# A change to a kernel

A Trainium2 kernel in raw Bass. Each change is traced through the code before it is run; then its result is given, and at the end why.

## The inputs

From the reference program:

~~~python
D_MODEL = 1024
BATCH = 1
SEQ = 256
DEPTH = 2
N_META = 16
N_HEADS = 16
N_KV_HEADS = 4
HEAD_DIM = 64
GROUP = N_HEADS // N_KV_HEADS
WINDOW = 128
BLOCK = 128
ATTN_SCALE = 1.0 / math.sqrt(HEAD_DIM)
Q_DIM = N_HEADS * HEAD_DIM
KV_DIM = N_KV_HEADS * HEAD_DIM
QKV_DIM = Q_DIM + 2 * KV_DIM
NEG_INF = -1e30
NUM_BUCKETS = 32
MAX_EXACT = NUM_BUCKETS // 2
MAX_DISTANCE = 128
RWKV_HEAD = 64
RWKV_HEADS = D_MODEL // RWKV_HEAD
D_DECAY_LORA = 64
D_AAA_LORA = 64
D_GATE_LORA = 160
GN_EPS = 64e-5
D_FF = int(round(8 * D_MODEL / 3 / 256)) * 256
N_EXPERTS = 8
TOP_K = 2
D_FF_EXPERT = 7 * D_MODEL // 2
ALPHA = (2 * DEPTH) ** 0.25
BETA = (8 * DEPTH) ** -0.25
LN_EPS = 1e-5
N_ATTN = (DEPTH + 1) // 2
N_RWKV = DEPTH // 2
kernel_name = "hybrid_swa_sink_rwkv7_moe_deepnorm"
~~~

The reference program's inputs, by name, type and shape:

~~~text
x: float32 [1, 256, 1024]
meta_tokens: float32 [16, 1024]
rel_bias: float32 [32, 16]
ln_mix_g: float32 [2, 1024]
ln_mix_b: float32 [2, 1024]
ln_ffn_g: float32 [2, 1024]
ln_ffn_b: float32 [2, 1024]
attn_w_qkv: float32 [1, 1024, 1536]
attn_b_qkv: float32 [1, 1536]
attn_sinks: float32 [1, 16]
attn_w_o: float32 [1, 1024, 1024]
rwkv_mu: float32 [1, 6, 1024]
rwkv_w0: float32 [1, 1024]
rwkv_w1: float32 [1, 1024, 64]
rwkv_w2: float32 [1, 64, 1024]
rwkv_a0: float32 [1, 1024]
rwkv_a1: float32 [1, 1024, 64]
rwkv_a2: float32 [1, 64, 1024]
rwkv_g1: float32 [1, 1024, 160]
rwkv_g2: float32 [1, 160, 1024]
rwkv_k_k: float32 [1, 1024]
rwkv_k_a: float32 [1, 1024]
rwkv_r_k: float32 [1, 16, 64]
rwkv_w_rkv: float32 [1, 3, 1024, 1024]
rwkv_lnx_g: float32 [1, 1024]
rwkv_lnx_b: float32 [1, 1024]
rwkv_w_o: float32 [1, 1024, 1024]
ffn_w_gu: float32 [1, 1024, 5632]
ffn_w_down: float32 [1, 2816, 1024]
moe_router: float32 [1, 1024, 8]
moe_w_gu: float32 [1, 8, 1024, 7168]
moe_w_down: float32 [1, 8, 3584, 1024]
~~~

## The kernel

This version passes the check below. Parts that the changes do not touch are left out, as marked.

~~~python
from contextlib import ExitStack
import numpy as np
import concourse.bass as bass
from concourse import mybir
from concourse.alu_op_type import AluOpType as ALU
F32, I32 = mybir.dt.float32, mybir.dt.int32
F32R = mybir.dt.float32r
ACT = mybir.ActivationFunctionType
AX = mybir.AxisListType
P = 128
D = 1024
KC = D // P
N_META, SEQ = 16, 256
T = N_META + SEQ
HEADS, KV_HEADS, HD = 16, 4, 64
WINDOW = 128
D_FF, D_FFE, EXPERTS = 2816, 3584, 8
FT, FTE = D_FF // P, D_FFE // P
ALPHA = 4 ** 0.25
LN_EPS, GN_EPS = 1e-5, 64e-5
DECAY = float(np.exp(-0.5))
NEG = -1e30
TILES = 16
SLOTS = 7
SL_QK, SL_V, SL_WO = 0, 5, 6
SL_GU = SL_WO + 4
SL_DN = SL_GU + FT
SL_RKV = SL_DN + FT * KC // TILES
SL_O2 = SL_RKV + 12
# ... lines 30 to 32 left out
Q_TILES = [(0, 96, 96), (96, 96, 192), (192, 80, 272)]
KN_AT = [0, 96, 288]
KN_ALL = 560
Q_MAX = 96
LINE = 2 * T - 1
CH = 64
N_CH = -(-T // CH)
LEVELS = [2, 4, 8, 16, 32]
VECS = ["g0", "b0", "g1", "b1", "g2", "b2", "g3", "b3", "mu_r", "mu_k", "mu_v", "mu_w", "mu_a", "mu_g",
        "w0", "a0", "k_k", "k_a", "r_k", "lnx_g", "lnx_b", "b_q"]
VCOL = {n: KC * i for i, n in enumerate(VECS)}
VCOL["b_k"] = KC * len(VECS)
N_VEC = KC * len(VECS) + 2
def recurrence_order():
    def halves(names, c, i=0):
        return [(x, c, i, g) for x in names for g in range(2)]
    parts = {}
    for c in range(N_CH):
# ... lines 51 to 53 left out
        for i in range(len(levels_of(c))):
            parts["level", c, i] = (halves(["u"], c, i) + [(x, c, i, g) for g in range(2) for x in ("tu", "tut")],
                                    halves(["otm", "um", "t+"], c, i))
# ... lines 57 to 66 stand in the diff
        while state or ahead:
            if state:
# ... lines 69 to 73 left out
    return order, {x: n + 1 for n, x in enumerate(pe)}, {x: n + 1 for n, x in enumerate(dve)}
def tokens_of(c):
# ... lines 76 to 82 stand in the diff
CAP = 96
TOKENS = T - N_META
# ... lines 85 to 90 left out
LN_READY = 10
ARENA = 28800
SPARE = 2432
# ... lines 94 to 96 left out
MASKS = ["low2", "low2T", "upper_eq", "upper"] + [f"off{b}" for b in LEVELS] + ["eye64"]
def build(nc, A, OUT):
    ctx = ExitStack()
    with ctx:
        def sb(name, shape, dtype=F32):
            return ctx.enter_context(nc.sbuf_tensor(name, shape, dtype))
        def sem(name):
            return ctx.enter_context(nc.semaphore(name))
        ring = sb("ring", [P, SLOTS, TILES * P])
        h = sb("h", [P, KC, T])
        with nc.sbuf_tensor("z", [P, KC, T], F32) as z, nc.sbuf_tensor("sq", [P, KC, T], F32) as sq:
            pass
        z_r, sq_r = sb("z_rounded", [P, KC, T], F32R), sb("sq_rounded", [P, KC, T], F32R)
        rstd = sb("rstd", [P, T])
        eye = sb("eye", [P, P])
        ones_d = sb("ones_d", [P, P])
        same_head = sb("same_head", [P, P])
        mean_head = sb("mean_head", [P, P])
        vec = sb("vec", [P, N_VEC])
        wc = sb("wc", [P, KC, N_CH])
        flag = ctx.enter_context(nc.sbuf_tensor("flag", [P, 1], I32))
        with nc.sbuf_tensor("arena", [P, ARENA], F32) as arena, nc.sbuf_tensor("spare", [P, SPARE], F32) as spare:
            pass
        def rounded(name, start, shape):
            with ExitStack() as place:
                if start:
# ... lines 123 to 129 stand in the diff
            v = memory[:, start:start + n]
            if len(shape) == 1:
                return v
            names = "abcd"[:len(shape)]
            return v.rearrange(f"p ({' '.join(names)}) -> p {' '.join(names)}", **dict(zip(names, shape)))
        masks = carve(0, len(MASKS), CH, memory=spare)
        to_head = carve(len(MASKS) * CH, KC, HEADS, memory=spare)
        from_head = carve(len(MASKS) * CH + KC * HEADS, KC, P, memory=spare)[0:HEADS]
        def columns_of(l):
            return slice(N_META if l == 3 else 0, T)
        def v_of(name, m):
            return vec[:, VCOL[name] + m:VCOL[name] + m + 1]
        def v_all(name, n=T):
            return vec[:, VCOL[name]:VCOL[name] + KC].unsqueeze(2).broadcast_to([P, KC, n])
        qk = carve(0, 10, T)
        vn = carve(2720, 3, 256)
        bias = carve(3488, HEADS * KN_ALL)
        sb_ = carve(12448, 2, 2, T + 1)
        pr = carve(13540, 2, 2, T + 1)
        prT = carve(14632, 2, 2, 3, 96)
        o_hi = rounded("o_hi", 15784, [P, KC, T])
        o_lo = rounded("o_lo", 15784 + KC * T, [P, KC, T])
        line = carve(17960, 2 * LINE)
# ... lines 153 to 173 left out
        r_ = carve(0, KC, T)
        k_ = carve(2176, KC, T)
        v_ = carve(4352, KC, T)
        kk = carve(6528, KC, T)
        a_ = carve(8704, KC, T)
# ... lines 179 to 194 stand in the diff
        b_ra, k_ra, bk_nat = pair[0:2], pair[2:4], pair[4:6]
        mrb, ltm = [x[:, 0] for x in b_ra], [x[:, 1] for x in b_ra]
# ... lines 197 to 225 left out
        before = next_of(EXPERTS, EXPERTS)
# ... lines 227 to 241 left out
        hi_free, slab_used = sem("rounded_weights_used"), sem("slab_multiplied")
# ... lines 243 to 245 left out
        mix_hi_set, mix_split = sem("mix_rounded"), sem("mix_split")
# ... lines 247 to 251 left out
        x_hi_ps, x_lo_ps = sem("gathered_hi_in_psum"), sem("gathered_lo_in_psum")
        x_hi_kept, x_lo_kept = sem("gathered_hi_kept"), sem("gathered_lo_kept")
# ... lines 254 to 260 stand in the diff
        s_line_out = sem("bias_line_stored")
        s_bias = [sem(f"bias{t}_loaded") for t in range(len(Q_TILES))]
        s_ones = sem("ones_row_set")
        qkv_kept = sem("qkv_kept")
# ... lines 265 to 272 left out
        ln_dve = [sem(f"ln{i}_vector_steps") for i in range(4)]
        ln_act = [sem(f"ln{i}_scalar_steps") for i in range(4)]
# ... lines 275 to 281 stand in the diff
        gn_dve, gn_act, gn_pe = sem("gn_vector_steps"), sem("gn_scalar_steps"), sem("gn_sums")
# ... lines 283 to 320 left out
        def _(pool):
            pool.dma_start(bv[0:1, :], A["b_v"]).then_inc(s_bv, 16)
            pool.dma_start(sinks[:, :], A["sinks"].broadcast_to([P, HEADS])).then_inc(s_sinks, 16)
            pool.dma_start(vec[:, :], A["vecs"]).then_inc(s_const, 16)
            pool.dma_start(eye[:, :], A["squares"][:, 0:P]).then_inc(s_const, 16)
            pool.dma_start(ones_d[:, :], A["squares"][:, P:2 * P]).then_inc(s_const, 16)
            pool.dma_start(same_head[:, :], A["squares"][:, 2 * P:3 * P]).then_inc(s_const, 16)
            pool.dma_start(mean_head[:, :], A["squares"][:, 3 * P:4 * P]).then_inc(s_const, 16)
            pool.dma_start(masks[:, :, :], A["masks"]).then_inc(s_const, 16)
            pool.dma_start(to_head[:, :, :], A["to_head"]).then_inc(s_const, 16)
# ... lines 331 to 349 stand in the diff
            pool.dma_start(places, A["places"][:, 0:PASSES * CAP + P]).then_inc(s_router, 16)
            pool.dma_start(ones[:, :], A["places"][:, PASSES * CAP + P:]).then_inc(s_router, 16)
        @block.tensor
        def _(pe):
            def products(n, b, width, pieces, tokens_stay=False, before=None):
# ... lines 355 to 369 left out
            def linear(base, outs, chunks, x_hi, x_lo, ready, kept=None, before_out=0):
                for n in range(base, base + outs * chunks // TILES):
                    tiles = [divmod((n - base) * TILES + t, chunks) for t in range(TILES)]
                    def before(t):
                        m, k = tiles[t]
                        if k == 0 and kept is not None and m + before_out >= 8:
                            pe.wait_ge(kept, m + before_out - 7)
                        if m == 0:
                            pe.wait_ge(ready[0], ready[1] + k)
                    products(n, n % 2, P, [(t, x_hi(k), x_lo(k), PS[:, m, 0:T], k == 0, k == chunks - 1)
                                           for t, (m, k) in enumerate(tiles)], before=before)
# ... lines 381 to 402 left out
                def before(t):
                    m, k = 2 * n + t // 8, t % 8
                    if k == 0 and m >= 8:
                        pe.wait_ge(qkv_kept, m - 7)
                    if m == 0:
                        pe.wait_ge(h_split, k + 1)
# ... lines 409 to 422 left out
            def scores(u):
                t, m = units[u]
                q0, qn, kn = Q_TILES[t]
                if u >= 2:
# ... lines 427 to 433 stand in the diff
                kn = Q_TILES[units[u][0]][2]
                return [(i, min(P, kn - P * i)) for i in range(-(-kn // P))]
            def probs_times_values(u):
                t, m = units[u]
                qn = Q_TILES[t][1]
# ... lines 439 to 467 left out
            with pe.Fori(0, FT // 2) as j:
                for f in range(2):
                    def before(t):
                        if t == 0:
                            pe.wait_ge(gu_free, 2 * j + (f + 1))
                        if f == 0 and t < 8:
                            pe.wait_ge(h_split, KC + t + 1)
                    products(2 * j + (SL_GU + f), (SL_GU + f) % 2, P,
                             [(t, h_hi[:, t % 8, :], h_lo[:, t % 8, :], PS[:, 2 * f + t // 8, 0:T], t % 8 == 0, t % 8 == 7)
                              for t in range(TILES)], before=before)
# ... lines 478 to 508 stand in the diff
                    mm = pe.matmul(PS[:, m, 0:T], square, x(m), start=True, stop=True)
                mm.then_inc(done, 1)
            def head_rows(wait, value, done):
                pe.wait_ge(wait, value)
                for m in range(KC):
                    mm = pe.matmul(PS[0:HEADS, 0, 0:T], to_head[:, m, :], sq[:, m, :], start=m == 0, stop=m == KC - 1)
                mm.then_inc(done, 1)
            def rows_to_features(wait, value, done):
                pe.wait_ge(wait, value)
# ... lines 518 to 527 stand in the diff
                    for i, (lhsT, rhs) in enumerate(pairs):
# ... lines 529 to 531 left out
                mm.then_inc(c_pe, 1)
# ... lines 533 to 552 left out
            state = lambda m, p: st[64 * p:64 * p + 64, m, :]
# ... lines 554 to 560 stand in the diff
                if part == "first":
                    A, B, K, V = (by_feature(x, c) for x in (kk, a_, k_, v_))
# ... lines 563 to 587 left out
                elif part == "x":
                    pairs = [(by_token(mak[q], c, n), by_token(vnat[q], c, CH))]
                    if c:
                        pairs.append((by_feature(kk, c), state))
                    for g in range(2):
                        dv(g, "vnat", c)
                        if c:
# ... lines 595 to 600 stand in the diff
                        dv(g, "t+", c, last)
                        per_head(g, 6, n, CH, (by_token(ttm[q], c, n), by_token(xm, c, CH)))
                elif part == "y":
                    pairs = [(by_token(sam, c, CH), by_token(mrb[q], c, n)),
                             (by_token(vnat[q], c, CH), by_token(mrk[q], c, n))]
                    if c:
                        pairs.append((state, by_feature(r_, c)))
# ... lines 608 to 614 stand in the diff
            head_sums(mean_head[:, :], lambda m: r_[:, m, :], c_dve, len(DV), gn_pe)
# ... lines 616 to 619 left out
            pe.wait_ge(ln_act[2], LN_READY + 7)
# ... lines 621 to 741 left out
        def _(act):
            def round_slab(n):
                act.wait_ge(loaded[n % SLOTS], 16 * (n // SLOTS + 1))
                if n >= 2:
                    act.wait_ge(hi_free, n - 1)
                    act.wait_ge(slab_taken, n - 1)
                act.activation(w_hi[:, n % 2, :], ring[:, n % SLOTS, :], ACT.Copy).then_inc(hi_set, 1)
# ... lines 749 to 763 left out
            for k in range(KC):
                act.activation(sq_r[:, k, :], h[:, k, :], ACT.Copy).then_inc(h_hi_set, 1)
# ... lines 766 to 768 left out
            for m in range(10):
                if m % 2 == 0:
# ... lines 771 to 777 stand in the diff
                n = min(P, T - P * t)
                act.activation(vn[0:n, t, :], PS[0:n, 2 + t, 0:256], ACT.Copy).then_inc(qkv_kept, 1)
            units = [(t, m) for t in range(3) for m in range(8)]
            def exps(u):
                q0, qn, kn = Q_TILES[units[u][0]]
                act.wait_ge(sc_dve, 4 * (u + 1))
                for p in range(2):
                    a = act.activation(pr[0:qn, u % 2, p, 0:kn + 1], sb_[0:qn, u % 2, p, 0:kn + 1], ACT.Exp,
                                       bias=negm[0:qn, u % 2, p:p + 1], accum_out=den[0:qn, u % 2, p:p + 1])
# ... lines 787 to 793 left out
            for u, (t, m) in enumerate(units):
                q0, qn, kn = Q_TILES[t]
                if u + 1 < len(units):
                    exps(u + 1)
                act.wait_ge(pT_ps, u + 1)
# ... lines 799 to 807 stand in the diff
            keep_out(len(units) - 1)
# ... lines 809 to 814 left out
            for f in range(FT):
# ... lines 816 to 819 left out
                act.activation(sg[:, :], PS[:, 2 * (f % 2), 0:T], ACT.Sigmoid).then_inc(dense_sig, 1)
                if f:
                    round_hidden(f - 1)
            round_hidden(FT - 1)
# ... lines 824 to 861 stand in the diff
            round_slab(SL_O2)
            act.wait_ge(gn_dve, 1)
            act.activation(sq[:, :, :], r_[:, :, 0:T], ACT.Square).then_inc(gn_act, 1)
            act.wait_ge(gn_dve, 2)
            act.activation(rstd[0:HEADS, :], rstd[0:HEADS, :], ACT.Sqrt).then_inc(gn_act, 1)
# ... lines 867 to 940 left out
        def _(dve):
# ... lines 942 to 944 left out
                def step(self, ins):
                    self.n = self.n + 1
                    ins.then_inc(self.s, 1)
                    dve.wait_ge(self.s, self.n)
                def mark(self, ins):
                    self.n = self.n + 1
                    ins.then_inc(self.s, 1)
            tt = lambda o, a, b, op=ALU.mult: dve.tensor_tensor(out=o, in0=a, in1=b, op=op)
            def split_slab(n):
                dve.wait_ge(hi_set, n + 1)
                if n >= 2:
                    dve.wait_ge(slab_used, n - 1)
                tt(w_lo[:, n % 2, :], ring[:, n % SLOTS, :], w_hi[:, n % 2, :].bitcast(F32), ALU.subtract)\
                    .then_inc(slab_taken, 1)
            def left(lo, x, hi, wait, value, done):
                dve.wait_ge(wait, value)
                tt(lo, x, hi.bitcast(F32), ALU.subtract).then_inc(done, 1)
# ... lines 962 to 1040 left out
            for f in range(FT):
# ... lines 1042 to 1045 left out
                tt(gu[:, :], sg[:, :], PS[:, 2 * (f % 2), 0:T]).then_inc(dense_gate, 1)
                dve.wait_ge(dense_gate, f + 1)
                tt(dh[:, f % 2, :], gu[:, :], PS[:, 2 * (f % 2) + 1, 0:T]).then_inc(gu_free, 1)
                if f:
                    split_hidden(f - 1)
# ... lines 1051 to 1126 stand in the diff
                ins.then_inc(c_dve, 1)
                steps.append(ins)
            def begin():
                if len(steps) > 1:
                    dve.wait_ge(c_dve, len(steps) - 1)
# ... lines 1132 to 1134 left out
            for part, c, *level in order:
# ... lines 1136 to 1173 left out
                elif part == "level":
                    both(None, otm, ltm[q], mask(f"off{LEVELS[i]}", n))
                    both("u", um, 0)
                    for g in range(2):
                        dve.wait_ge(c_pe, PT["tut", c, i, g])
# ... lines 1179 to 1191 stand in the diff
            dve.wait_ge(c_dve, len(DV))
            s = Steps(gn_dve)
            y = r_[:, :, :]
            dve.wait_ge(c_pe, len(PT))
# ... lines 1196 to 1346 left out
def slabs_of(tiles):
    n = tiles.shape[0] // TILES
    return tiles.reshape(n, TILES, P, P).transpose(0, 2, 1, 3).reshape(n, P, TILES * P)
def tiles_of(w):
    k, m = w.shape
    return w.reshape(k // P, P, m // P, P).transpose(2, 0, 1, 3).reshape(-1, P, P)
# ... lines 1353 to 1381 left out
    before = np.broadcast_to((np.arange(8)[None, :] < np.arange(8)[:, None]).astype(np.float32), (P, 8, 8))
# ... lines 1383 to 1386 left out
    to_head = np.zeros((P, KC, HEADS), np.float32)
    from_head = np.zeros((HEADS, KC, P), np.float32)
# ... lines 1389 to 1395 left out
def layout(x, meta_tokens, rel_bias, ln_mix_g, ln_mix_b, ln_ffn_g, ln_ffn_b, attn_w_qkv, attn_b_qkv, attn_sinks,
# ... lines 1397 to 1402 left out
    wq, wk, wv = wqkv[:, :D][:, feats], wqkv[:, D:D + 256], wqkv[:, D + 256:]
# ... lines 1404 to 1410 stand in the diff
        parts += [gate_up.reshape(GROUPS * SL_GROUP, P, TILES * P), down]
    vecs = [ln_mix_g[0], ln_mix_b[0], ln_ffn_g[0], ln_ffn_b[0], ln_mix_g[1], ln_mix_b[1], ln_ffn_g[1], ln_ffn_b[1],
# ... lines 1413 to 1421 stand in the diff
        "slabs": np.concatenate(parts, 0),
# ... lines 1423 to 1436 left out
    A = {n[3:]: nc.dram_tensor(n, a.shape, F32, kind="ExternalInput").ap() for n, a in arrays.items()}
# ... lines 1438 to 1441 left out
~~~

## The check

Each version is built for the chip and then run in the instruction-level simulator with its race detector on. The run must end, and the outputs must be finite and agree with the reference within bounds. A version can fail by a data race, a semaphore race, a deadlock, NaN or inf, wrong values, a read of memory that it has not written, or a refusal by the build. The simulator fills memory that was never written with NaN and refuses most reads of bytes that still belong to an earlier tile.

## Change 1, to the kernel above

~~~diff
--- before.py
+++ after.py
@@ -57,10 +57,12 @@
         parts["x", c] = halves(["x"], c), halves(["xm"], c)
         parts["sa", c] = halves(["sa"], c), halves(["sam"], c)
         parts["y", c] = halves(["y"], c), halves(["y"], c)
+        parts["rk", c] = [], [("rk", c, 0, 0), ("rkr", c, 0, 0)]
+        parts["bonus", c] = halves(["bonus"], c), halves(["bonus"], c)
         parts["s", c] = halves(["s"], c), halves(["st0", "st"], c)
     order = [("first", 0)] + [("level", 0, i) for i in range(len(levels_of(0)))]
     for c in range(N_CH):
-        state = [("x", c), ("sa", c), ("y", c)] + ([("s", c)] if c < N_CH - 1 else [])
+        state = [("x", c), ("rk", c), ("sa", c), ("bonus", c), ("y", c)] + ([("s", c)] if c < N_CH - 1 else [])
         ahead = []
         if c + 1 < N_CH:
             ahead = [("first", c + 1)] + [("level", c + 1, i) for i in range(len(levels_of(c + 1)))]
@@ -76,7 +78,12 @@
     return min(CH, T - CH * c)
 def levels_of(c):
     return [b for b in LEVELS if b < tokens_of(c)]
-PRE_KN, PRE_KK, PRE_SCAN, PRE_LAST = 8, 11, 6, 19
+PRE = {n: i + 1 for i, n in enumerate(["omk", "restart", "starts", "scan0", "scan1", "a_em", "k_em", "k", "sums",
+                                       "root", "kk0", "kk1", "kk2", "a", "kk_e1", "wc", "st"])}
+PRE_A = {n: i + 1 for i, n in enumerate(["e1", "em", "em_omk", "kk", "square", "sqrt"])}
+ITEMS = [("g", 0), ("g", 1)] + [x for m in range(KC) for x in
+                                [("w", m), ("a", m)] + ([("g", m + 2)] if m + 2 < KC else [])]
+R_BANK = [0, 1, 2, 3, 2, 3, 0, 1]
 GROUP = 512
 GROUPS = D_FFE // GROUP
 SL_GROUP = 4
@@ -123,7 +130,7 @@
                     place.enter_context(nc.sbuf_tensor(f"before_{name}", [P, start], F32R))
                 return place.enter_context(nc.sbuf_tensor(name, shape, F32R))
         PS = ctx.enter_context(nc.psum_tensor("PS", [P, 8, 512], F32))
-        scratch = nc.dram_tensor("bias_lines", (HEADS, Q_MAX, 2 * LINE), F32, kind="Internal").ap()
+        scratch = nc.dram_tensor("bias_lines", (HEADS, 2 * LINE), F32, kind="Internal").ap()
         def carve(start, *shape, memory=arena):
             n = int(np.prod(shape))
             assert start + n <= memory.shape[1], (start, shape)
@@ -179,16 +186,21 @@
         cum = carve(10880, KC, T)
         g_ = carve(13056, KC, T)
         OV = 15232
-        mix = carve(OV, 2, KC, T)
-        mix_hi, mix_lo = sq_r, rounded("mix_lo", 6528, [P, KC, T])
-        lora1 = carve(8704, KC, 288)
-        lora2 = carve(OV + 5376, 4, D)
+        mix_w, mix_a, mix_g = carve(0, KC, T), carve(2176, KC, T), carve(4352, KC, T)
+        lora1 = carve(12928, KC, 288)
+        g2 = carve(17408, 2, D)
+        w2a2 = carve(19584, D)
+        hidden = carve(6528, 3, T)
+        mix = [carve(OV, KC, T), carve(0, KC, T), carve(OV, KC, T)]
+        mix_hi = [sq_r, rounded("mix_k_hi", 6528, [P, KC, T]), sq_r]
+        mix_lo = [rounded("mix_lo", OV, [P, KC, T]), rounded("mix_k_lo", 0, [P, KC, T])]
+        mix_lo.append(mix_lo[0])
+        omk = carve(1856, KC, memory=spare)
+        restart = carve(1856 + KC, 2, T, memory=spare)
         out_hi = rounded("out_hi", 2176, [P, KC, T])
         out_lo = rounded("out_lo", 4352, [P, KC, T])
-        t1 = carve(OV, KC, T)
         e1 = carve(OV + T * KC, KC, T)
-        em = carve(OV + 2 * T * KC, KC, T)
-        restart = z
+        em = cum
         slot = [carve(OV + 512 * i, KC, CH) for i in range(7)]
         um, otm, xm, sam, st, *vnat = slot
         pair = [carve(OV + 512 * (7 + 2 * i), 2, KC, CH) for i in range(6)]
@@ -254,7 +266,7 @@
         s_const = sem("consts_loaded")
         s_attn = sem("attn_consts_loaded")
         s_h0, s_bv, s_sinks = sem("h0_loaded"), sem("value_bias_loaded"), sem("sinks_loaded")
-        s_lora = sem("lora_loaded")
+        s_lora1, s_lora2 = sem("lora_in_loaded"), sem("lora_out_loaded")
         s_router = sem("router_loaded")
         s_line_ps = sem("bias_line_in_psum")
         s_line = sem("bias_line_kept")
@@ -275,7 +287,8 @@
         mixed, xx_steps = sem("mixed"), sem("shift_steps")
         rkv_kept = sem("rkv_kept")
         l1_ps, l1_kept = sem("lora_in_psum"), sem("lora_kept")
-        l2_ps, l2_kept = sem("lora_out_in_psum"), sem("lora_out_kept")
+        l2_ps, l2_kept, g_kept = sem("lora_out_in_psum"), sem("lora_wa_kept"), sem("lora_g_kept")
+        r_kept = sem("r_times_decay_kept")
         pads = sem("pads_cleared")
         pre_dve, pre_act, pre_pe = sem("prep_vector_steps"), sem("prep_scalar_steps"), sem("prep_sums")
         c_dve, c_pe = sem("chunk_vector_steps"), sem("chunk_products")
@@ -331,19 +344,18 @@
             pool.dma_start(from_head[:, :, :], A["from_head"]).then_inc(s_const, 16)
             pool.memset(ones_row[0:1, :], 1.0).then_inc(s_ones, 1)
             pool.wait_ge(s_line, 3)
-            pool.dma_start(scratch, line[0:HEADS, :].unsqueeze(1).broadcast_to([HEADS, Q_MAX, 2 * LINE]))\
+            pool.dma_start(scratch, line[0:HEADS, :])\
                 .then_inc(s_line_out, 16)
             pool.wait_ge(s_line_out, 16)
             for t, (q0, qn, kn) in enumerate(Q_TILES):
                 for s, k0, k1 in ((0, 0, N_META), (1, N_META, kn)):
-                    src = bass.AP(tensor=scratch.tensor, offset=s * LINE + T - 1 - q0 + k0,
-                                  ap=[[2 * LINE - 1, qn], [Q_MAX * 2 * LINE, HEADS], [1, k1 - k0]])
+                    src = bass.AP(tensor=scratch.tensor, offset=s * LINE + T - q0 - qn + k0,
+                                  ap=[[1, qn], [2 * LINE, HEADS], [1, k1 - k0]])
                     pool.dma_start(bias_of(t)[0:qn, :, k0:k1], src).then_inc(s_bias[t], 16)
-            pool.wait_ge(ln_act[1], LN_READY + 7)
-            pool.wait_ge(slab_used, SL_RKV)
-            pool.dma_start(lora1[:, :, :], A["lora1"]).then_inc(s_lora, 16)
-            pool.wait_ge(slab_used, SL_O2)
-            pool.dma_start(lora2[:, :, :], A["lora2"]).then_inc(s_lora, 16)
+            pool.wait_ge(slab_used, SL_DN + 2)
+            pool.dma_start(lora1[:, :, :], A["lora1"]).then_inc(s_lora1, 16)
+            pool.dma_start(w2a2, A["lora2"][:, 0, :]).then_inc(s_lora2, 16)
+            pool.dma_start(g2[:, :, :], A["lora2"][:, 1:3, :]).then_inc(s_lora2, 16)
             pool.wait_ge(slab_used, SL_MOE)
             pool.dma_start(router[:, :, :], A["router"]).then_inc(s_router, 16)
             pool.dma_start(before[:, :, :], A["before"]).then_inc(s_router, 16)
@@ -427,7 +439,7 @@
                     pe.wait_ge(sc_dve, 4 * (u - 1))
                 for p in range(2):
                     o = slice(64 * p, 64 * p + 64)
-                    mm = pe.matmul(PS[0:qn, 2 * (u % 2) + p, 0:kn], qk[o, m, q0:q0 + qn],
+                    mm = pe.matmul(PS[0:qn, 2 * (u % 2) + p, 0:kn], qk[o, m, T - q0 - qn:T - q0],
                                    qk[o, 8 + m // 4, 0:kn], start=True, stop=True)
                 mm.then_inc(sc_ps, 1)
             def parts(u):
@@ -478,31 +490,82 @@
             pe.wait_ge(gu_free, FT + 2)
             linear(SL_DN, 8, FT, lambda k: dh_hi[:, k, :], lambda k: dh_lo[:, k, :], (dense_split, 1))
             layer_norm(1)
+            pe.wait_ge(s_lora1, 16)
+            for k in range(KC):
+                pe.wait_ge(mixed, k + 1)
+                for c0, n, b in ((128, 128, 2), (256, 32, 3)):
+                    mm = pe.matmul(PS[0:n, b, 0:T], lora1[:, k, c0:c0 + n], mix_g[:, k, :],
+                                   start=k == 0, stop=k == KC - 1)
+            mm.then_inc(l1_ps, 1)
+            for k in range(KC):
+                pe.wait_ge(mixed, 8 + 2 * (k + 1))
+                for p, x in ((0, mix_w), (1, mix_a)):
+                    mm = pe.matmul(PS[64 * p:64 * p + 64, 4, 0:T], lora1[:, k, 64 * p:64 * p + 64], x[:, k, :],
+                                   start=k == 0, stop=k == KC - 1)
+            mm.then_inc(l1_ps, 1)
+            def bank_free(i):
+                if i >= 8:
+                    x = ITEMS[i - 8][0] == "g"
+                    pe.wait_ge(g_kept if x else l2_kept,
+                               len([0 for y in ITEMS[:i - 7] if (y[0] == "g") == x]))
+            pe.wait_ge(s_lora2, 32)
+            pe.wait_ge(l1_kept, 1)
+            for i, (name, m) in enumerate(ITEMS):
+                at = slice(P * m, P * (m + 1))
+                if name == "g":
+                    bank_free(i)
+                    pe.matmul(PS[:, i % 8, 0:T], g2[:, 0, at], hidden[:, 1, :], start=True, stop=False)
+                    pe.matmul(PS[:, i % 8, 0:T], g2[0:32, 1, at], hidden[0:32, 2, :], start=False, stop=True)\
+                        .then_inc(l2_ps, 1)
+                elif name == "w":
+                    pe.wait_ge(l1_kept, 2)
+                    bank_free(i)
+                    bank_free(i + 1)
+                    for p in range(2):
+                        pe.matmul(PS[:, (i + p) % 8, 0:T], w2a2[64 * p:64 * p + 64, at],
+                                  hidden[64 * p:64 * p + 64, 0, :], start=True, stop=True).then_inc(l2_ps, 1)
+            def head_rows_of_k():
+                pe.wait_ge(pre_act, PRE_A["square"])
+                pe.wait_ge(rkv_kept, 16)
+                for m in range(KC):
+                    mm = pe.matmul(PS[0:HEADS, 7, 0:T], to_head[:, m, :], z[:, m, :], start=m == 0, stop=m == KC - 1)
+                mm.then_inc(pre_pe, 1)
+            def norms_of_k():
+                pe.wait_ge(pre_dve, PRE["root"])
+                pe.wait_ge(r_kept, 2)
+                for m in range(6):
+                    pe.matmul(PS[:, (4 + m) % 8, 0:T], from_head[:, m, :], rstd[0:HEADS, :], start=True, stop=True)
+                for m in range(6, KC):
+                    for i in range(2):
+                        mm = pe.matmul(PS[:, 4 + 2 * (m - 6) + i, T:T + T // 2], from_head[:, m, :],
+                                       rstd[0:HEADS, T // 2 * i:T // 2 * (i + 1)], start=True, stop=True)
+                mm.then_inc(pre_pe, 1)
             for i in range(3):
-                linear(SL_RKV + 4 * i, 8, KC, lambda k: mix_hi[:, k, :], lambda k: mix_lo[:, k, :],
-                       (mix_split, 8 * i + 1), rkv_kept, before_out=8 * i)
-            pe.wait_ge(s_lora, 32)
-            pe.wait_ge(rkv_kept, 24)
-            for i, c0, n, b in ((3, 0, 64, 0), (4, 64, 64, 1), (5, 128, 128, 2), (5, 256, 32, 3)):
-                pe.wait_ge(mixed, 8 * (i + 1))
-                for k in range(KC):
-                    mm = pe.matmul(PS[0:n, b, 0:T], lora1[:, k, c0:c0 + n], mix[:, i % 2, k, :],
-                                   start=k == 0, stop=k == KC - 1)
-                mm.then_inc(l1_ps, 1)
-            pe.wait_ge(l1_kept, 4)
-            for i in range(24):
-                j, m = i // 8, i % 8
-                if i >= 8:
-                    pe.wait_ge(l2_kept, i - 7)
-                if j < 2:
-                    mm = pe.matmul(PS[:, i % 8, 0:T], lora2[0:64, j, m * P:(m + 1) * P], sq[0:64, j, :],
-                                   start=True, stop=True)
-                else:
-                    pe.matmul(PS[:, i % 8, 0:T], lora2[:, 2, m * P:(m + 1) * P], sq[:, 2, :],
-                              start=True, stop=False)
-                    mm = pe.matmul(PS[:, i % 8, 0:T], lora2[0:32, 3, m * P:(m + 1) * P], sq[0:32, 3, :],
-                                   start=False, stop=True)
-                mm.then_inc(l2_ps, 1)
+                for n in range(SL_RKV + 4 * i, SL_RKV + 4 * (i + 1)):
+                    base = SL_RKV + 4 * i
+                    def before(t):
+                        m, k = divmod((n - base) * TILES + t, KC)
+                        if k == 0:
+                            if i == 0:
+                                bank_free(len(ITEMS) + m)
+                            elif i == 1:
+                                pe.wait_ge(rkv_kept, m + 1)
+                            elif m < 4:
+                                pe.wait_ge(rkv_kept, 8 + m + 1)
+                            elif m < 6:
+                                pe.wait_ge(r_kept, m - 1)
+                            else:
+                                pe.wait_ge(pre_dve, PRE["kk1"])
+                        if m == 0:
+                            pe.wait_ge(mix_split, 8 * i + k + 1)
+                    products(n, n % 2, P, [(t, mix_hi[i][:, k, :], mix_lo[i][:, k, :],
+                                            PS[:, R_BANK[m] if i == 2 else m, 0:T], k == 0, k == KC - 1)
+                                           for t in range(TILES) for m, k in [divmod((n - base) * TILES + t, KC)]],
+                             before=before)
+                    if i == 2 and n == base:
+                        head_rows_of_k()
+                    if i == 2 and n == base + 1:
+                        norms_of_k()
             def head_sums(square, x, wait, value, done):
                 pe.wait_ge(wait, value)
                 for m in range(KC):
@@ -518,10 +581,6 @@
                 for m in range(KC):
                     mm = pe.matmul(PS[:, m, 0:T], from_head[:, m, :], rstd[0:HEADS, :], start=True, stop=True)
                 mm.then_inc(done, 1)
-            pe.wait_ge(l2_kept, 24)
-            head_rows(pre_act, 1, pre_pe)
-            rows_to_features(pre_dve, PRE_KN, pre_pe)
-            head_sums(same_head[:, :], lambda m: t1[:, m, :], pre_dve, PRE_KK, pre_pe)
             def per_head(g, b, n_out, width, *pairs, col=0):
                 for m in range(4 * g, 4 * g + 4):
                     at = col + CH * (m - 4 * g)
@@ -554,7 +613,8 @@
             order, _, DV = recurrence_order()
             def dv(g, name, c, i=0):
                 pe.wait_ge(c_dve, DV[name, c, i, g])
-            pe.wait_ge(pre_dve, PRE_LAST)
+            pe.wait_ge(r_kept, 8)
+            pe.wait_ge(pre_dve, PRE["st"])
             for part, c, *level in order:
                 n, q = tokens_of(c), c % 2
                 last = len(levels_of(c)) - 1
@@ -595,6 +655,15 @@
                             dv(g, "st", c - 1)
                             dv(g, "y", c - 1)
                         per_head(g, 4, n, CH, *pairs)
+                elif part == "bonus":
+                    dv(0, "rkr", c)
+                    for g in range(2):
+                        if c:
+                            dv(g, "bonus", c - 1)
+                        for m in range(4 * g, 4 * g + 4):
+                            mm = pe.matmul(PS[:, 4 + g, 256 + CH * (m % 4):256 + CH * (m % 4) + n], same_head[:, :],
+                                           z[:, m, CH * c:CH * c + n], start=True, stop=True)
+                        mm.then_inc(c_pe, 1)
                 elif part == "sa":
                     for g in range(2):
                         dv(g, "xm", c)
@@ -608,7 +677,7 @@
                     for g in range(2):
                         dv(g, "sam", c)
                         per_head(g, 4, 64, n, *pairs)
-                else:
+                elif part == "s":
                     for g in range(2):
                         per_head(g, 6, 64, CH, (by_token(bnat[q], c, CH), by_token(sam, c, CH)),
                                  (by_token(knat[q], c, CH), by_token(vnat[q], c, CH)))
@@ -771,7 +840,8 @@
                     round_slab(m // 2 + 2)
                 act.wait_ge(slab_used, m // 2 + 1)
                 b = v_of("b_q", m) if m < 8 else v_of("b_k", m - 8)
-                act.activation(qk[:, m, :], PS[:, m % 8, 0:T], ACT.Identity, bias=b).then_inc(qkv_kept, 1)
+                act.activation(qk[:, m, ::-1] if m < 8 else qk[:, m, :], PS[:, m % 8, 0:T], ACT.Identity, bias=b)\
+                    .then_inc(qkv_kept, 1)
             round_slab(SL_V + 2)
             act.wait_ge(slab_used, SL_V + 1)
             for t in range(3):
@@ -799,9 +869,9 @@
                 full, part = kn // P, kn % P
                 src = PS[:, 4:6, 0:288].rearrange("p b (i q) -> p b i q", i=3)
                 if full:
-                    a = act.activation(prT[:, u % 2, :, 0:full, 0:qn], src[:, :, 0:full, 0:qn], ACT.Copy)
+                    a = act.activation(prT[:, u % 2, :, 0:full, 0:qn], src[:, :, 0:full, qn - 1::-1], ACT.Copy)
                 if part:
-                    a = act.activation(prT[0:part, u % 2, :, full, 0:qn], src[0:part, :, full, 0:qn], ACT.Copy)
+                    a = act.activation(prT[0:part, u % 2, :, full, 0:qn], src[0:part, :, full, qn - 1::-1], ACT.Copy)
                 a.then_inc(pT_kept, 1)
                 if u >= 1:
                     keep_out(u - 1)
@@ -824,38 +894,56 @@
             for n in range(SL_DN, SL_RKV):
                 round_slab(n + 2)
             layer_norm(1)
-            def round_mix(i):
-                if i:
-                    act.wait_ge(slab_used, SL_RKV + 4 * i)
-                for k in range(KC):
-                    act.wait_ge(mixed, 8 * i + k + 1)
-                    act.activation(mix_hi[:, k, :], mix[:, i % 2, k, :], ACT.Copy).then_inc(mix_hi_set, 1)
-            for i in range(3):
-                round_mix(i)
-                for n in range(SL_RKV + 4 * i, SL_RKV + 4 * (i + 1)):
-                    if n + 2 < SL_O2:
-                        round_slab(n + 2)
+            def round_mix(i, ks):
+                for k in ks:
+                    act.wait_ge(mixed, 24 + 8 * i + k + 1)
+                    act.activation(mix_hi[i][:, k, :], mix[i][:, k, :], ACT.Copy).then_inc(mix_hi_set, 1)
+            act.wait_ge(l1_ps, 1)
+            act.activation(hidden[:, 1, :], PS[:, 2, 0:T], ACT.Sigmoid)
+            act.activation(hidden[0:32, 2, :], PS[0:32, 3, 0:T], ACT.Sigmoid).then_inc(l1_kept, 1)
+            act.wait_ge(l1_ps, 2)
+            act.activation(hidden[0:64, 0, :], PS[0:64, 4, 0:T], ACT.Tanh)
+            act.activation(hidden[64:128, 0, :], PS[64:128, 4, 0:T], ACT.Copy).then_inc(l1_kept, 1)
+            for i, (name, m) in enumerate(ITEMS):
+                if name == "g":
+                    continue
+                act.wait_ge(l2_ps, i + 1)
+                out, bias = (cum, "w0") if name == "w" else (a_, "a0")
+                act.activation(out[:, m, :], PS[:, i % 8, 0:T], ACT.Sigmoid, bias=v_of(bias, m)).then_inc(l2_kept, 1)
+                if name == "a":
+                    round_mix(0, [m])
+            for j in range(12):
+                n = SL_RKV + j
+                if n + 2 < SL_O2:
+                    round_slab(n + 2)
+                if j == 7:
+                    act.wait_ge(pre_dve, PRE["a_em"])
+                    for k in range(KC):
+                        a = act.activation(em[:, k, :], em[:, k, :], ACT.Copy, scale=omk[:, k:k + 1])
+                    a.then_inc(pre_act, 1)
+                if j < 8:
                     act.wait_ge(slab_used, n + 1)
-                    for m in (2 * (n - SL_RKV) % 8, 2 * (n - SL_RKV) % 8 + 1):
-                        act.activation((r_, k_, v_)[i][:, m, 0:T], PS[:, m, 0:T], ACT.Copy).then_inc(rkv_kept, 1)
-            for i, (n, f) in enumerate(((64, ACT.Tanh), (64, ACT.Copy), (128, ACT.Sigmoid), (32, ACT.Sigmoid))):
-                act.wait_ge(l1_ps, i + 1)
-                act.activation(sq[0:n, i, :], PS[0:n, i, 0:T], f).then_inc(l1_kept, 1)
-            for i in range(24):
-                j, m = i // 8, i % 8
-                act.wait_ge(l2_ps, i + 1)
-                if j < 2:
-                    a = act.activation((cum, a_)[j][:, m, 0:T], PS[:, m, 0:T], ACT.Sigmoid,
-                                       bias=v_of(("w0", "a0")[j], m))
-                else:
-                    a = act.activation(g_[:, m, :], PS[:, m, 0:T], ACT.Copy)
-                a.then_inc(l2_kept, 1)
-            act.wait_ge(pre_dve, 1)
-            act.activation(sq[:, :, :], kk[:, :, :], ACT.Square).then_inc(pre_act, 1)
-            act.wait_ge(pre_dve, PRE_SCAN)
-            act.activation(e1[:, :, :], cum[:, :, :], ACT.Exp, scale=-DECAY).then_inc(pre_act, 1)
-            act.activation(em[:, :, :], cum[:, :, :], ACT.Exp, scale=DECAY).then_inc(pre_act, 1)
-            act.wait_ge(pre_dve, PRE_KN - 1)
+                    for m in (2 * j % 8, 2 * j % 8 + 1):
+                        act.activation((v_, k_)[j // 4][:, m, :], PS[:, m, 0:T], ACT.Copy).then_inc(rkv_kept, 1)
+                if j in (0, 1):
+                    round_mix(1, range(4 * j, 4 * j + 4))
+                if j == 4:
+                    act.wait_ge(pre_dve, PRE["scan1"])
+                    act.activation(e1[:, :, :], cum[:, :, :], ACT.Exp, scale=-DECAY).then_inc(pre_act, 1)
+                if j in (5, 6):
+                    round_mix(2, range(4 * (j - 5), 4 * (j - 5) + 4))
+                if j == 5:
+                    act.wait_ge(pre_act, PRE_A["e1"])
+                    act.activation(em[:, :, :], cum[:, :, :], ACT.Exp, scale=DECAY).then_inc(pre_act, 1)
+                if j == 7:
+                    act.wait_ge(rkv_kept, 16)
+                    for k in range(KC):
+                        a = act.activation(kk[:, k, :], k_[:, k, :], ACT.Copy, scale=v_of("k_k", k))
+                    a.then_inc(pre_act, 1)
+                    act.wait_ge(mixed, 48)
+                    act.wait_ge(pre_act, PRE_A["kk"])
+                    act.activation(z[:, :, :], kk[:, :, :], ACT.Square).then_inc(pre_act, 1)
+            act.wait_ge(pre_dve, PRE["sums"])
             act.activation(rstd[0:HEADS, :], rstd[0:HEADS, :], ACT.Sqrt).then_inc(pre_act, 1)
             act.wait_ge(c_dve, len(recurrence_order()[2]))
             act.wait_ge(c_pe, len(recurrence_order()[1]))
@@ -1051,76 +1139,114 @@
             split_hidden(FT - 1)
             residual(1, SL_DN, FT)
             layer_norm(1)
-            dve.wait_ge(ln_act[1], LN_READY + 7)
             s = Steps(xx_steps)
-            s.mark(dve.tensor_tensor(out=z[:, :, 1:T], in0=h[:, :, 0:T - 1], in1=h[:, :, 1:T], op=ALU.subtract))
-            s.step(dve.tensor_scalar(z[:, :, 0:1], h[:, :, 0:1], -1.0, None, ALU.mult))
-            def mixture(i, k):
-                name = ("mu_r", "mu_k", "mu_v", "mu_w", "mu_a", "mu_g")[i]
-                dve.scalar_tensor_tensor(out=mix[:, i % 2, k, :], in0=z[:, k, :], scalar=v_of(name, k),
+            def shift(k):
+                dve.wait_ge(ln_act[1], LN_READY + k)
+                tt(z[:, k, 1:T], h[:, k, 0:T - 1], h[:, k, 1:T], ALU.subtract)
+                s.mark(dve.tensor_scalar(z[:, k, 0:1], h[:, k, 0:1], -1.0, None, ALU.mult))
+            def mixture(out, name, k):
+                dve.scalar_tensor_tensor(out=out[:, k, :], in0=z[:, k, :], scalar=v_of(name, k),
                                          in1=h[:, k, :], op0=ALU.mult, op1=ALU.add).then_inc(mixed, 1)
             def split_mix(i, k):
-                dve.wait_ge(mixed, 8 * i + k + 1)
-                left(mix_lo[:, k, :], mix[:, i % 2, k, :], mix_hi[:, k, :], mix_hi_set, 8 * i + k + 1, mix_split)
-            mixture(0, 0)
+                dve.wait_ge(mixed, 24 + 8 * i + k + 1)
+                left(mix_lo[i][:, k, :], mix[i][:, k, :], mix_hi[i][:, k, :], mix_hi_set, 8 * i + k + 1, mix_split)
+            def keep_gate(m):
+                i = ITEMS.index(("g", m))
+                dve.wait_ge(l2_ps, i + 1)
+                dve.tensor_copy(g_[:, m, :], PS[:, i % 8, 0:T]).then_inc(g_kept, 1)
+            shift(0)
             for k in range(KC):
                 if k + 1 < KC:
-                    mixture(0, k + 1)
+                    shift(k + 1)
+                dve.wait_ge(xx_steps, k + 1)
+                mixture(mix_g, "mu_g", k)
+            for k in range(KC):
+                mixture(mix_w, "mu_w", k)
+                mixture(mix_a, "mu_a", k)
+            for k in range(KC):
+                mixture(mix[0], "mu_v", k)
+                if k in (4, 6):
+                    keep_gate((k - 4) // 2)
+            for k in range(KC):
+                if k + 2 < KC:
+                    keep_gate(k + 2)
                 split_mix(0, k)
-            for i in range(3):
-                for n in range(SL_RKV + 4 * i, SL_RKV + 4 * (i + 1)):
-                    if n + 2 < SL_O2:
-                        split_slab(n + 2)
-                    if n == SL_RKV + 4 * i:
-                        for k in range(KC):
-                            mixture(i + 1, k)
-                if i < 2:
-                    for k in range(KC):
-                        split_mix(i + 1, k)
-            for k in range(KC):
-                mixture(4, k)
-            dve.wait_ge(l1_ps, 1)
-            for k in range(KC):
-                mixture(5, k)
             s = Steps(pre_dve)
             flat = lambda x: x.rearrange("p a b -> p (a b)")
-            dve.wait_ge(rkv_kept, 24)
-            s.step(tt(kk[:, :, :], k_[:, :, :], v_all("k_k")))
-            s.step(dve.memset(restart[:, :, :], 1.0))
+            def pre(name, ins):
+                s.step(ins)
+                assert s.n == PRE[name], name
+            def keep_r(m):
+                dve.wait_ge(pre_act, PRE_A["e1"])
+                tt(r_[:, m, :], PS[:, R_BANK[m], 0:T], e1[:, m, :]).then_inc(r_kept, 1)
+            pre("omk", dve.tensor_scalar(omk, vec[:, VCOL["k_a"]:VCOL["k_a"] + KC], -1.0, 1.0, ALU.mult, ALU.add))
+            pre("restart", dve.memset(restart[:, :, :], 1.0))
             for c in range(N_CH):
                 i = dve.memset(restart[:, :, CH * c:CH * c + 1], 0.0)
-            s.step(i)
-            dve.wait_ge(l2_kept, 16)
-            s.step(dve.scalar_tensor_tensor(out=t1[:, :, :], in0=a_[:, :, :], scalar=-1.0, in1=v_all("k_a"),
-                                            op0=ALU.add, op1=ALU.mult))
-            s.step(dve.scalar_tensor_tensor(out=k_[:, :, :], in0=t1[:, :, :], scalar=1.0, in1=k_[:, :, :],
-                                            op0=ALU.add, op1=ALU.mult))
-            s.step(dve.tensor_tensor_scan(flat(cum), flat(restart), flat(cum), 0.0, ALU.mult, ALU.add))
-            assert s.n == PRE_SCAN
-            dve.wait_ge(pre_pe, 1)
-            s.mark(dve.tensor_scalar(rstd[0:HEADS, :], PS[0:HEADS, 0, 0:T], 1e-24, None, ALU.max))
-            dve.wait_ge(pre_act, 4)
-            s.step(dve.reciprocal(rstd[0:HEADS, :], rstd[0:HEADS, :]))
-            assert s.n == PRE_KN
-            s.step(tt(t1[:, :, :], r_[:, :, :], k_[:, :, :]))
-            s.step(tt(t1[:, :, :], t1[:, :, :], v_all("r_k")))
-            dve.wait_ge(pre_pe, 2)
-            s.step(tt(kk[:, :, :], kk[:, :, :], PS[:, :, 0:T]))
-            assert s.n == PRE_KK
-            s.step(dve.scalar_tensor_tensor(out=a_[:, :, :], in0=a_[:, :, :], scalar=-1.0, in1=kk[:, :, :],
-                                            op0=ALU.mult, op1=ALU.mult))
-            s.step(tt(r_[:, :, :], r_[:, :, :], e1[:, :, :]))
-            s.step(tt(a_[:, :, :], a_[:, :, :], em[:, :, :]))
-            s.step(tt(k_[:, :, :], k_[:, :, :], em[:, :, :]))
-            for c in range(N_CH):
-                i = tt(kk[:, :, CH * c + 1:CH * c + tokens_of(c)], kk[:, :, CH * c + 1:CH * c + tokens_of(c)],
-                       e1[:, :, CH * c:CH * c + tokens_of(c) - 1])
-            s.step(i)
-            s.step(dve.tensor_copy(wc[:, :, 0:N_CH - 1], e1[:, :, CH - 1:CH * (N_CH - 1):CH]))
-            dve.wait_ge(pre_pe, 3)
-            s.step(tt(z[:, :, :], PS[:, :, 0:T], v_[:, :, :]))
-            s.step(dve.memset(st[:, :, :], 0.0))
-            assert s.n == PRE_LAST
+            pre("starts", i)
+            for j in range(12):
+                n = SL_RKV + j
+                if n + 2 < SL_O2:
+                    split_slab(n + 2)
+                if j in (0, 1):
+                    for k in range(4 * j, 4 * j + 4):
+                        mixture(mix[1], "mu_k", k)
+                if j in (1, 2):
+                    for k in range(4 * (j - 1), 4 * j):
+                        split_mix(1, k)
+                if j in (2, 3):
+                    dve.wait_ge(l2_kept, 16)
+                    for k in range(4 * (j - 2), 4 * (j - 1), 2):
+                        i = dve.tensor_tensor_scan(flat(cum[:, k:k + 2, :]), flat(restart), flat(cum[:, k:k + 2, :]),
+                                                   0.0, ALU.mult, ALU.add)
+                    pre(f"scan{j - 2}", i)
+                if j in (4, 5):
+                    for k in range(4 * (j - 4), 4 * (j - 4) + 4):
+                        mixture(mix[2], "mu_r", k)
+                if j in (5, 6):
+                    for k in range(4 * (j - 5), 4 * (j - 4)):
+                        split_mix(2, k)
+                if j == 6:
+                    dve.wait_ge(pre_act, PRE_A["em"])
+                    pre("a_em", tt(a_[:, :, :], a_[:, :, :], em[:, :, :]))
+                if j == 7:
+                    dve.wait_ge(pre_act, PRE_A["em_omk"])
+                    for k in range(KC):
+                        i = dve.scalar_tensor_tensor(out=em[:, k, :], in0=a_[:, k, :], scalar=v_of("k_a", k),
+                                                     in1=em[:, k, :], op0=ALU.mult, op1=ALU.add)
+                    pre("k_em", i)
+                if j == 8:
+                    dve.wait_ge(slab_used, n + 1)
+                    keep_r(0)
+                    keep_r(1)
+                    dve.wait_ge(pre_act, PRE_A["kk"])
+                    pre("k", tt(k_[:, :, :], k_[:, :, :], em[:, :, :]))
+                    dve.wait_ge(pre_pe, 1)
+                    s.mark(dve.tensor_scalar(rstd[0:HEADS, :], PS[0:HEADS, 7, 0:T], 1e-24, None, ALU.max))
+                    dve.wait_ge(pre_act, PRE_A["sqrt"])
+                    pre("root", dve.reciprocal(rstd[0:HEADS, :], rstd[0:HEADS, :]))
+                if j == 9:
+                    dve.wait_ge(slab_used, n + 1)
+                    keep_r(2)
+                    keep_r(3)
+                    dve.wait_ge(pre_pe, 2)
+                    s.mark(tt(kk[:, 0:4, :], kk[:, 0:4, :], PS[:, 4:8, 0:T]))
+                    s.mark(tt(kk[:, 4:6, :], kk[:, 4:6, :], PS[:, 0:2, 0:T]))
+                    parts = kk[:, 6:8, :].rearrange("p m (i t) -> p (m i) t", i=2)
+                    pre("kk2", tt(parts, parts, PS[:, 4:8, T:T + T // 2]))
+                    pre("a", dve.scalar_tensor_tensor(out=a_[:, :, :], in0=a_[:, :, :], scalar=-1.0, in1=kk[:, :, :],
+                                                      op0=ALU.mult, op1=ALU.mult))
+                    for c in range(N_CH):
+                        t = CH * c + tokens_of(c)
+                        i = tt(kk[:, :, CH * c + 1:t], kk[:, :, CH * c + 1:t], e1[:, :, CH * c:t - 1])
+                    pre("kk_e1", i)
+                    pre("wc", dve.tensor_copy(wc[:, :, 0:N_CH - 1], e1[:, :, CH - 1:CH * (N_CH - 1):CH]))
+                if j > 9:
+                    dve.wait_ge(slab_used, n + 1)
+                    keep_r(2 * j - 16)
+                    keep_r(2 * j - 15)
+            dve.wait_ge(r_kept, 8)
+            pre("st", dve.memset(st[:, :, :], 0.0))
             order, PT, DV = recurrence_order()
             steps = []
             def step(ins):
@@ -1179,13 +1305,25 @@
                         begin()
                         t = t_both[q][:, :, 4 * g:4 * g + 4, 0:n]
                         step(tt(t, t, PS[:, 2 + g, :].rearrange("p (k m t) -> p k m t", k=2, m=4)[:, :, :, 0:n], ALU.add))
+                elif part == "rk":
+                    rk = z[:, :, CH * c:CH * c + n]
+                    begin()
+                    step(tt(rk, r_[:, :, CH * c:CH * c + n], k_[:, :, CH * c:CH * c + n]))
+                    dve.wait_ge(c_dve, len(steps))
+                    step(tt(rk, rk, v_all("r_k", n)))
+                elif part == "bonus":
+                    for g in range(2):
+                        at = (slice(None), slice(4 * g, 4 * g + 4), slice(CH * c, CH * c + n))
+                        dve.wait_ge(c_pe, PT["bonus", c, 0, g])
+                        begin()
+                        step(tt(z[at], PS[:, 4 + g, 256:512].rearrange("p (m t) -> p m t", m=4)[:, :, 0:n], v_[at]))
                 elif part == "x":
                     both("x", xm, 4, width=CH)
                 elif part == "sa":
                     both("sa", sam, 6, width=CH)
                 elif part == "y":
                     both("y", r_[:, :, CH * c:CH * c + n], 4)
-                else:
+                elif part == "s":
                     both("s", st, st, 6, ALU.add, width=CH)
                     both(None, st, st, wc[:, :, c:c + 1].broadcast_to([P, KC, CH]), width=CH)
             assert len(steps) == len(DV)
@@ -1404,7 +1542,7 @@
     v_slab = wv.reshape(KC, P, 256).transpose(1, 0, 2).reshape(1, P, KC * 256)
     parts = [slabs_of(tiles_of(np.concatenate([wq, wk], 1))), v_slab, slabs_of(tiles_of(attn_w_o[0][feats])),
              slabs_of(gate_up_tiles(ffn_w_gu[0])), slabs_of(tiles_of(ffn_w_down[0]))]
-    parts += [slabs_of(tiles_of(rwkv_w_rkv[0, i])) for i in range(3)] + [slabs_of(tiles_of(rwkv_w_o[0]))]
+    parts += [slabs_of(tiles_of(rwkv_w_rkv[0, i])) for i in (2, 1, 0)] + [slabs_of(tiles_of(rwkv_w_o[0]))]
     for e in range(EXPERTS):
         down = moe_w_down[0, e].reshape(FTE // 2, 2, P, D).transpose(0, 2, 1, 3).reshape(FTE // 2, P, 2 * D)
         gate_up = moe_w_gu[0, e].reshape(2, KC // 2, P, 2, GROUPS, GROUP).transpose(4, 3, 0, 2, 1, 5)
@@ -1413,9 +1551,9 @@
             *rwkv_mu[0][[0, 2, 3, 1, 4, 5]], rwkv_w0[0], rwkv_a0[0], rwkv_k_k[0], rwkv_k_a[0],
             rwkv_r_k[0].reshape(-1), rwkv_lnx_g[0], rwkv_lnx_b[0], bqkv[:D][feats], bqkv[D:D + 256]]
     lora1 = np.concatenate([rwkv_w1[0], rwkv_a1[0], rwkv_g1[0]], 1).reshape(KC, P, 288).transpose(1, 0, 2)
-    lora2 = np.zeros((P, 4, D), np.float32)
-    lora2[0:64, 0], lora2[0:64, 1] = rwkv_w2[0], rwkv_a2[0]
-    lora2[:, 2], lora2[0:32, 3] = rwkv_g2[0][0:P], rwkv_g2[0][P:]
+    lora2 = np.zeros((P, 3, D), np.float32)
+    lora2[0:64, 0], lora2[64:, 0] = rwkv_w2[0], rwkv_a2[0]
+    lora2[:, 1], lora2[0:32, 2] = rwkv_g2[0][0:P], rwkv_g2[0][P:]
     h0 = np.concatenate([meta_tokens, x[0]], 0)
     return {
         "h0": h0.T.reshape(KC, P, T).transpose(1, 0, 2),
~~~

### Trace

1. The hunks in order.
- `recurrence_order`: adds parts `rk` (no PE entry) and `bonus`; state order is x, rk, sa, bonus, y, s.
- Constants: `PRE`, `PRE_A`, `ITEMS` (24 entries), `R_BANK`.
- `scratch` shrinks to (HEADS, 2*LINE).
- Arena: `mix_*`, `lora1`, `g2`, `w2a2`, `hidden`, `omk`, `restart` move; `em = cum`.
- Semaphores: `s_lora1`, `s_lora2`, `g_kept`, `r_kept`.
- Pool: bias lines read with step 1; LoRA loads start at `SL_DN + 2`.
- PE: reversed queries; LoRA before R/K/V; `head_rows_of_k`, `norms_of_k`; bonus products into banks 4 and 5, columns 256 to 511.
- ACT: reversed `qk` and `prT`; reordered preparation.
- DVE: split mixtures, `keep_gate`, `keep_r`, `rk`, `bonus`.
- Host: slab order 2, 1, 0; `lora2` with three columns.

2. Does the reversal keep the bias right? Row j of tile t holds query q0+qn-1-j. The old offset T-1-q+k0 becomes T-q0-qn+j+k0, which is the new offset with step 1. Queries are stored at T-1-q, so `T - q0 - qn:T - q0` holds the tile reversed, and `qn - 1::-1` turns it back in `prT`. The values agree.

3. LoRA memory. `lora1` is 12928..15232, `mix[0]` 15232..17408, `g2` 17408..19456, `w2a2` 19584..20608, `hidden` 6528..7344. `cum` ends at 13056 and overlaps `lora1`, but ACT writes it only after `l2_ps` reaches 3, which the PE reaches after the last `lora1` product. The FFN buffers that may share 12928..20608 during the down projection lie in left-out lines, so that stays undecided.

4. Can a LoRA bank be overwritten early? Item 8 (w2) uses bank 0 and waits for item 0 (g0): `g_kept` 1. Item 9 waits for item 1: `g_kept` 2. Item 16 (g6) waits for item 8: `l2_kept` 5. V output m waits through `bank_free(24 + m)` for item 16+m, the last user of bank m. Banks 2 to 4 of the first LoRA stage are released by `l1_kept` 1 and 2, since item 2 waits for 2. The w and a products use different row tiles but different banks, which is what the Trainium skill's PSUM page requires.

5. Is there a cycle at the gates? DVE writes five value mixtures before `keep_gate(0)`. ACT reaches a0 and a1 needing only `mixed` 25 and 26. `keep_gate(4)` is item 10, needing item 2, kept by ACT before any round that waits on DVE splits. `split_mix(0, k)` needs ACT at a_k, and those PE items depend on gates already kept. No cycle appears.

6. R/K/V buffers. `mix[2]` overwrites 15232 onward at j=4, after `split_slab(SL_RKV + 6)` waits `slab_used` SL_RKV+5, so the V products are over. `kk` overwrites `mix_k_hi` after `slab_used` SL_RKV+8. `z` is overwritten with the squares of `kk` after `mixed` 48; 8+16+8+8+8 is 48. `r_` overwrites `mix_k_lo` at j=8 after slab SL_RKV+8, which follows all K products.

7. Preparation counts. DVE emits omk 1 through wc 16 and st 17 in the order of `PRE`; the marks give sums 9, kk0 11, kk1 12. ACT emits e1, em, em_omk, kk, square, sqrt in the order of `PRE_A`. Each scan takes two chunks of 272 against `restart` of 2x272, reset at each chunk start. `em` becomes em(1-k_a)+a·em·k_a, equal to the old key factor times em.

8. Norm banks. Norms 0 to 5 use banks 4..7, 0, 1; norms 6 and 7 sit at columns 272..407 of banks 4 to 7. Banks 0 and 1 are released by `r_kept` 2, bank 7 by `root`. R outputs 4 and 5 reuse banks 2 and 3 after `r_kept` 3 and 4; outputs 6 and 7 reuse banks 0 and 1 after `kk1`. DVE at j=8 waits for sqrt; ACT first rounds SL_RKV+11, needing PE slab SL_RKV+9, whose split came at j=7. That chain ends.

9. Recurrence, `rk`. r carries exp(-x) and k exp(x), so their product restores r·k. DVE does `rk` before `y` writes `r_`, and PE waits for `rkr` before reading `z`. Can bonus products write bank 4 while `xm` is read? DVE order puts xm 0 and 1 before rkr, so `dv(0, "rkr", c)` closes that.

10. Can `y` write bank 4 while the bonus is read? PE does `per_head(g, 4, 64, n, *pairs)` for y after only `dv(g, "sam", c)`. Half g of x and y uses bank 4+g, as `both("x", xm, 4)` and the bonus address `PS[:, 4 + g, 256:512]` indicate. DVE order is sam 0, sam 1, bonus 0, bonus 1, y 0, y 1. The count for sam is therefore below that of the bonus read.

11. Last chunk, c=4: `ahead` is empty, so the parts are x, rk, sa, bonus, y with nothing between. PE issues bonus g0 and g1, each incrementing `c_pe`, then waits for sam 0 and starts y g0 in bank 4. DVE, after sam 1, waits for `PT["bonus", 4, 0, 0]` and reads bank 4, columns 256..511. Once sam 0 has counted, neither waits for the other. The bonus wait of the next chunk is `dv(g, "bonus", c - 1)` and does not exist for this y; `begin` orders only DVE against itself.

12. Do disjoint columns excuse it? y takes columns 0..255 and the bonus 256..511, but both lie in one 2 KiB bank and the same partitions. The Trainium skill's PSUM page says a TensorE write and a VectorE read in one bank and quadrant at once raise a collision even at disjoint columns. For g=1 the same holds in bank 5.

13. Remaining places. `s` uses banks 6 and 7, with sam already read through y's wait. The host slab order V, K, R matches `mix[0..2]`, and `lora2` columns match the loads. `st` overlaps `e1`, but is cleared after `r_kept` 8.

14. Forecast: the arithmetic and waits of the preparation hold. The fault met first is the unordered PE write of y and DVE read of the bonus in banks 4 and 5, a PSUM bank conflict. The unseen FFN layout is a lesser doubt.

Verdict before the run: it fails with a data race (chance of passing: 14 in 100).

### Result

The version failed with a data race.

~~~text
PsumBankConflict: PSUM bank conflict (core 0): DVE READ(PS) and the earlier PE WRITE(PS) both use PSUM bank 4, partitions 0-31, and nothing orders them: the earlier instruction is PE instruction #5149 and engine DVE is only synchronized with PE instructions through #5140.
Prior Instruction I-5040 :  PE Matmult out=[dt.float32@PS_set+2048:[[4096, 64], [1, 16]]] in=[dt.float32@arena_set+256:[[28800, 64], [1, 16]], dt.float32@arena_set+17280:[[28800, 64], [1, 64]]] start_tensor_calc=False stop_tensor_calc=True tile_size=(64, 64) tile_position=(0, 0) 
Current Instruction I-24428 : DVE TensorTensor wait:S[chunk_vector_steps]>=277 out=[dt.float32@z_set+256:[[2176, 128], [272, 4], [1, 16]]] in=[dt.float32@PS_set+2304:[[4096, 128], [64, 4], [1, 16]], dt.float32@arena_set+4608:[[28800, 128], [272, 4], [1, 16]]] op=AluOpType.mult  update:S[chunk_vector_steps]++1
~~~

## Trying a fix

Steps 10 to 12 found it. `PS_set+2048` is the first `y` product, bank 4, `c` = 4, PE #5149; `PS_set+2304` is column 256 of that bank, the DVE `bonus` read, ordered only through #5140. `y` must wait for `bonus` of its half.

~~~diff
--- before.py
+++ after.py
@@ -677,4 +677,5 @@
                     for g in range(2):
                         dv(g, "sam", c)
+                        dv(g, "bonus", c)
                         per_head(g, 4, 64, n, *pairs)
                 elif part == "s":
~~~

The new wait orders each half's `y` products behind the DVE read of its bank, for every chunk. It cannot close a cycle: both `bonus` products are issued before it, and DVE's two `bonus` steps need only those products and earlier steps. No count changes, since the wait increments nothing. What remains is a fault after the recurrence or wrong values that the conflict hid; the printed arithmetic agrees, so that weighs little. Chance of passing: 88 in 100.

The patched version passed the check.

The run confirms that one wait in `y` ends the conflict; nothing was run on a chip. It cures the fault in both halves. One detail of the cause is false: "the first `y` product". The printed matmul has `start_tensor_calc=False` and reads `r_` and `st`, so it adds the third pair of `y`, the `(state, by_feature(r_, c))` pair.

## Why change 1 failed

The deciding rule is on the Trainium skill's PSUM page: a TensorE write and a VectorE read of one bank and quadrant need an order, whatever columns they use. Before the change, `dv(g, "sam", c)` was enough, since the xm read that it covers was the last one of that bank before y. If the two overlap in time on the chip, it raises an error and the read can return wrong data (not run).

The trace in hindsight. The forecast was right. Steps 10 and 11 decided it, and the message names the last chunk, half 0, and the disjoint columns of step 12. Step 1 lists `omk` and `restart` under the arena, while both are carved from `spare`; the forecast does not rest on that. Step 10 inferred the half-to-bank mapping of `both` and `per_head`, whose bodies are left out in whole or in part; the printed offset of the `y` product confirms it for `per_head` in half 0 alone. The bank 5 case of half 1 follows from the same code, but no run shows it. Step 3's doubt about the unseen feed-forward buffers was not settled by the failure; the patched version keeps the LoRA placement and passes.

To carry over. When a new product is put into the spare columns of a PSUM bank, check that it is ordered against every other engine's access to that bank in the same 32-partition quadrants, whatever the columns: the product itself after the earlier reads, and the next PE write after the read of the product, not just after an earlier step.
